# Per-slice waits on the normed activations ahead of the first weight products, with the norm's PSUM root banks chosen per norm

A Trainium2 kernel in raw Bass, reviewed for correctness before it was run.

## The reference

~~~python
import math
import jax
import jax.numpy as jnp
from jax import lax
import numpy as np
D_MODEL = 1024
BATCH = 1
SEQ = 1024
DEPTH = 2
DEC_BATCH = 8
DEC_SEQ = 4
PAST_LEN = 2048
PAGE_SIZE = 128
N_EVEN = (DEPTH + 1) // 2
N_ODD = DEPTH // 2
CONV_CH = D_MODEL // 2
CONV_W = 3
DA_HEADS = 4
DA_DIM = D_MODEL // (4 * DA_HEADS)
DA_WIDTH = 2 * DA_HEADS * DA_DIM
IN0 = 3 * CONV_CH + 3 * DA_WIDTH
ML_HEADS = 4
ML_DIM = D_MODEL // ML_HEADS
ML_CHUNK = 64
IN1 = 4 * D_MODEL + 2 * ML_HEADS
D_FF = -(-8 * D_MODEL // (3 * 256)) * 256
Q_BLOCK = 128
EPS = 1e-6
kernel_name = "hybrid_conv_diffattn_mlstm_decode_step"
def rmsnorm(x, g):
    xf = x.astype(jnp.float32)
    y = xf * lax.rsqrt(jnp.mean(xf * xf, axis=-1, keepdims=True) + EPS)
    return (y * g.astype(jnp.float32)).astype(x.dtype)
def swiglu(x, w_gu, w_down):
    gate, up = jnp.split(x @ w_gu, 2, axis=-1)
    return (jax.nn.silu(gate) * up) @ w_down
def lambda_init(layer):
    return 0.8 - 0.6 * math.exp(-0.3 * layer)
def short_conv(u, conv_w, buf):
    s = u.shape[1]
    ext = jnp.concatenate([buf.astype(u.dtype), u], axis=1)
    y = ext[:, 0:s] * conv_w[0]
    for j in range(1, CONV_W):
        y = y + ext[:, j:j + s] * conv_w[j]
    return y, ext[:, s:]
def diff_attend(q, k, v, mask, lam):
    s = jnp.einsum('bqhcd,bkhcd->bhcqk', q, k).astype(jnp.float32) * (DA_DIM ** -0.5)
    s = jnp.where(mask, s, -jnp.inf)
    p = jax.nn.softmax(s, axis=-1)
    w = p[:, :, 0] - lam * p[:, :, 1]
    return jnp.einsum('bhqk,bkhe->bqhe', w.astype(v.dtype), v)
def mixer_conv_diffattn(u, conv_buf, past_k, past_v, w_in, conv_w, lam_vec, subln_g, w_out, lam_init):
    b, s, _ = u.shape
    proj = u @ w_in
    gate_b, gate_c, xin, q, k, v = jnp.split(
        proj, [CONV_CH, 2 * CONV_CH, 3 * CONV_CH, 3 * CONV_CH + DA_WIDTH, 3 * CONV_CH + 2 * DA_WIDTH], axis=-1)
    conv_y, conv_new = short_conv(gate_c * xin, conv_w, conv_buf)
    y_conv = gate_b * conv_y
    lf = lam_vec.astype(jnp.float32)
    lam = jnp.exp(jnp.sum(lf[0] * lf[1])) - jnp.exp(jnp.sum(lf[2] * lf[3])) + lam_init
    q = q.reshape(b, s, DA_HEADS, 2, DA_DIM)
    k_rows = k.reshape(b, s, DA_HEADS, 2 * DA_DIM)
    v_rows = v.reshape(b, s, DA_HEADS, 2 * DA_DIM)
    if past_k is None:
        keys = k_rows.reshape(b, s, DA_HEADS, 2, DA_DIM)
        n_blk = s // Q_BLOCK
        q_blocks = jnp.moveaxis(q.reshape(b, n_blk, Q_BLOCK, DA_HEADS, 2, DA_DIM), 1, 0)
        k_pos = jnp.arange(s)
        def one_block(args):
            q_blk, i = args
            q_pos = i * Q_BLOCK + jnp.arange(Q_BLOCK)
            return diff_attend(q_blk, keys, v_rows, k_pos[None, :] <= q_pos[:, None], lam)
        attn = lax.map(one_block, (q_blocks, jnp.arange(n_blk)))
        attn = jnp.moveaxis(attn, 0, 1).reshape(b, s, DA_HEADS, 2 * DA_DIM)
    else:
        p = past_k.shape[1]
        keys = jnp.concatenate([past_k.astype(k_rows.dtype), k_rows], axis=1).reshape(b, p + s, DA_HEADS, 2, DA_DIM)
        vals = jnp.concatenate([past_v.astype(v_rows.dtype), v_rows], axis=1)
        mask = jnp.arange(p + s)[None, :] <= (p + jnp.arange(s))[:, None]
        attn = diff_attend(q, keys, vals, mask, lam)
    attn = rmsnorm(attn, subln_g) * (1.0 - lam_init)
    mixed = jnp.concatenate([y_conv, attn.reshape(b, s, DA_WIDTH)], axis=-1) @ w_out
    return mixed, k_rows, v_rows, conv_new
def mlstm_chunkwise(q, k, v, log_i, log_f, c0, n0, m0):
    b, s, h, dh = q.shape
    L = ML_CHUNK if s % ML_CHUNK == 0 else s
    nc = s // L
    def chunks(a):
        a = a.reshape((b, nc, L, h) + a.shape[3:])
        return jnp.moveaxis(jnp.moveaxis(a, 1, 0), 3, 2)
    tri = jnp.tril(jnp.ones((L, L), dtype=bool))
    def step(carry, xs):
        c, n, m = carry
        qi, ki, vi, li, lf = xs
        bc = jnp.cumsum(lf, axis=-1)
        mt = bc + jnp.maximum(m[..., None], lax.cummax(li - bc, axis=2))
        log_d = bc[..., :, None] - bc[..., None, :] + li[..., None, :] - mt[..., :, None]
        dmat = jnp.exp(jnp.where(tri, log_d, -jnp.inf))
        inter = jnp.exp(bc + m[..., None] - mt)
        sqk = jnp.einsum('bhtd,bhsd->bhts', qi, ki) * dmat
        num = inter[..., None] * jnp.einsum('bhtd,bhde->bhte', qi, c) + jnp.einsum('bhts,bhse->bhte', sqk, vi)
        den = inter * jnp.einsum('bhtd,bhd->bht', qi, n) + jnp.sum(sqk, axis=-1)
        h_til = num / jnp.maximum(jnp.abs(den), jnp.exp(-mt))[..., None]
        m_end = mt[..., -1]
        w_end = jnp.exp(bc[..., -1:] - bc + li - m_end[..., None])
        decay = jnp.exp(bc[..., -1] + m - m_end)
        wk = w_end[..., None] * ki
        c_new = decay[..., None, None] * c + jnp.einsum('bhsd,bhse->bhde', wk, vi)
        n_new = decay[..., None] * n + jnp.sum(wk, axis=2)
        return (c_new, n_new, m_end), h_til
    (c, n, m), hs = lax.scan(step, (c0, n0, m0), (chunks(q), chunks(k), chunks(v), chunks(log_i), chunks(log_f)))
    hs = jnp.transpose(hs, (1, 0, 3, 2, 4)).reshape(b, s, h, dh)
    return hs, c, n, m
def mixer_mlstm(u, c0, n0, m0, w_in, b_if, mh_g, w_out):
    b, s, _ = u.shape
    proj = u @ w_in
    q, k, v, o, gates = jnp.split(proj, [D_MODEL, 2 * D_MODEL, 3 * D_MODEL, 4 * D_MODEL], axis=-1)
    gates = gates.astype(jnp.float32) + b_if.astype(jnp.float32)
    log_i = gates[..., :ML_HEADS]
    log_f = jax.nn.log_sigmoid(gates[..., ML_HEADS:])
    def heads(a):
        return a.astype(jnp.float32).reshape(b, s, ML_HEADS, ML_DIM)
    h_til, c, n, m = mlstm_chunkwise(heads(q), heads(k) * (ML_DIM ** -0.5), heads(v), log_i, log_f,
                                     c0.astype(jnp.float32), n0.astype(jnp.float32), m0.astype(jnp.float32))
    hcell = jax.nn.sigmoid(heads(o)) * h_til
    hc = hcell - jnp.mean(hcell, axis=-1, keepdims=True)
    hn = hc * lax.rsqrt(jnp.mean(hc * hc, axis=-1, keepdims=True) + EPS)
    hn = hn.reshape(b, s, D_MODEL) * mh_g.astype(jnp.float32)
    return hn.astype(u.dtype) @ w_out, c, n, m
def trunk(x, state_conv, cache_k, cache_v, page_table, state_C, state_n, state_m, norms,
          w_in0, conv_w0, lam0, subln_g0, w_out0, w_in1, b_if1, mh_g1, w_out1, w_gu, w_down):
    h = x
    ks, vs, convs, cs, ns, ms = [], [], [], [], [], []
    for layer in range(DEPTH):
        j = layer // 2
        g = norms[layer]
        u = rmsnorm(h, g[0])
        if layer % 2 == 0:
            if cache_k is None:
                past_k = None
                past_v = None
            else:
                nb = page_table.shape[0]
                past_k = cache_k[j, page_table].reshape(nb, -1, DA_HEADS, 2 * DA_DIM)
                past_v = cache_v[j, page_table].reshape(nb, -1, DA_HEADS, 2 * DA_DIM)
            mix, k_rows, v_rows, conv_new = mixer_conv_diffattn(
                u, state_conv[j], past_k, past_v, w_in0[j], conv_w0[j], lam0[j], subln_g0[j], w_out0[j],
                lambda_init(layer))
            ks.append(k_rows)
            vs.append(v_rows)
            convs.append(conv_new)
        else:
            mix, c, n, m = mixer_mlstm(u, state_C[j], state_n[j], state_m[j], w_in1[j], b_if1[j], mh_g1[j], w_out1[j])
            cs.append(c)
            ns.append(n)
            ms.append(m)
        h = h + rmsnorm(mix, g[1])
        h = h + rmsnorm(swiglu(rmsnorm(h, g[2]), w_gu[layer], w_down[layer]), g[3])
    return h, jnp.stack(ks), jnp.stack(vs), jnp.stack(convs), jnp.stack(cs), jnp.stack(ns), jnp.stack(ms)
def setup_inputs(seed: int = 0) -> dict:
    key = jax.random.key(seed)
    ks = jax.random.split(key, 24)
    n_pages = PAST_LEN // PAGE_SIZE
    n_used = DEC_BATCH * n_pages
    n_phys = n_used + n_used // 4
    def nrm(k, shape, scale):
        return jax.random.normal(k, shape, jnp.float32) * scale
    return {
        'x_prompt': nrm(ks[0], (BATCH, SEQ, D_MODEL), 1.0),
        'x_sample': nrm(ks[1], (DEC_BATCH, DEC_SEQ, D_MODEL), 1.0),
        'cache_k': nrm(ks[2], (N_EVEN, n_phys, PAGE_SIZE, DA_HEADS, 2 * DA_DIM), 1.0),
        'cache_v': nrm(ks[3], (N_EVEN, n_phys, PAGE_SIZE, DA_HEADS, 2 * DA_DIM), 1.0),
        'state_conv': nrm(ks[4], (N_EVEN, DEC_BATCH, CONV_W - 1, CONV_CH), 1.0),
        'state_C': nrm(ks[5], (N_ODD, DEC_BATCH, ML_HEADS, ML_DIM, ML_DIM), ML_DIM ** -0.5),
        'state_n': nrm(ks[6], (N_ODD, DEC_BATCH, ML_HEADS, ML_DIM), 1.0),
        'state_m': nrm(ks[7], (N_ODD, DEC_BATCH, ML_HEADS), 1.0),
        'page_table': jax.random.permutation(ks[8], n_phys)[:n_used].reshape(DEC_BATCH, n_pages).astype(jnp.int32),
        'norms': 1.0 + nrm(ks[9], (DEPTH, 4, D_MODEL), 0.05),
        'w_in0': nrm(ks[10], (N_EVEN, D_MODEL, IN0), D_MODEL ** -0.5),
        'conv_w0': nrm(ks[11], (N_EVEN, CONV_W, CONV_CH), CONV_W ** -0.5),
        'lam0': nrm(ks[12], (N_EVEN, 4, DA_DIM), 0.1),
        'subln_g0': 1.0 + nrm(ks[13], (N_EVEN, 2 * DA_DIM), 0.05),
        'w_out0': nrm(ks[14], (N_EVEN, D_MODEL, D_MODEL), D_MODEL ** -0.5),
        'w_in1': nrm(ks[15], (N_ODD, D_MODEL, IN1), D_MODEL ** -0.5),
        'b_if1': jnp.concatenate([nrm(ks[16], (N_ODD, ML_HEADS), 0.1),
                                  3.0 + nrm(ks[17], (N_ODD, ML_HEADS), 0.1)], axis=-1),
        'mh_g1': 1.0 + nrm(ks[18], (N_ODD, D_MODEL), 0.05),
        'w_out1': nrm(ks[19], (N_ODD, D_MODEL, D_MODEL), D_MODEL ** -0.5),
        'w_gu': nrm(ks[20], (DEPTH, D_MODEL, 2 * D_FF), D_MODEL ** -0.5),
        'w_down': nrm(ks[21], (DEPTH, D_FF, D_MODEL), D_FF ** -0.5),
    }
def reference(x_prompt, x_sample, cache_k, cache_v, state_conv, state_C, state_n, state_m, page_table,
              norms, w_in0, conv_w0, lam0, subln_g0, w_out0, w_in1, b_if1, mh_g1, w_out1, w_gu, w_down):
    bp = x_prompt.shape[0]
    conv0 = jnp.zeros((N_EVEN, bp, CONV_W - 1, CONV_CH), x_prompt.dtype)
    c0 = jnp.zeros((N_ODD, bp, ML_HEADS, ML_DIM, ML_DIM), jnp.float32)
    n0 = jnp.zeros((N_ODD, bp, ML_HEADS, ML_DIM), jnp.float32)
    m0 = jnp.zeros((N_ODD, bp, ML_HEADS), jnp.float32)
    y_prompt, k_p, v_p, conv_p, c_p, n_p, m_p = trunk(
        x_prompt, conv0, None, None, None, c0, n0, m0, norms,
        w_in0, conv_w0, lam0, subln_g0, w_out0, w_in1, b_if1, mh_g1, w_out1, w_gu, w_down)
    y_sample, k_s, v_s, conv_s, c_s, n_s, m_s = trunk(
        x_sample, state_conv, cache_k, cache_v, page_table, state_C, state_n, state_m, norms,
        w_in0, conv_w0, lam0, subln_g0, w_out0, w_in1, b_if1, mh_g1, w_out1, w_gu, w_down)
    return (y_prompt, y_sample, k_p, v_p, conv_p, c_p, n_p, m_p, k_s, v_s, conv_s, c_s, n_s, m_s)
_drawn_inputs = setup_inputs
def setup_inputs(seed=0):
    import zlib
    import numpy as np
    out = dict(_drawn_inputs(seed))
    spreads = {}
    factors = {}
    for name, (base, spread) in spreads.items():
        noise = np.random.default_rng([zlib.crc32(name.encode()), seed]).standard_normal(out[name].shape)
        drawn = base * np.exp(spread * noise) if base else spread * noise
        out[name] = jnp.asarray(drawn.astype(out[name].dtype))
    for name, factor in factors.items():
        out[name] = (out[name] * factor).astype(out[name].dtype)
    return out
~~~

## The kernel before

This version passed the check below.

Parts that the change does not touch are left out, as marked.

~~~python
import math
from contextlib import ExitStack
import concourse.bass as bass
from concourse import mybir
F32 = mybir.dt.float32
F16 = mybir.dt.float16
I32 = mybir.dt.int32
ALU = mybir.AluOpType
ACT = mybir.ActivationFunctionType
AX = mybir.AxisListType
ds = bass.ds
P = 128
D = 1024
KD = D // P
SEQ = 1024
NB, NS = 8, 4
TS = NB * NS
T = SEQ + TS
GW = T // 3
NTT = SEQ // P + 1
CH = D // 2
HEADS = 4
HC = CH // P
PAGE = 128
NPG = 16
DFF = 2816
KF = 11
WS = 64.0
EPS = 1e-6
LAM_INIT = 0.8 - 0.6 * math.exp(0.0)
BIG = 1e30
MLD = 256
SCALE_DA = 64 ** -0.5
RING = 8
# ... lines 35 to 51 left out
def build(nc, x_p, x_s, cache_k, cache_v, state_conv, state_C, state_n, state_m, page_table, norms, w_in0,
# ... lines 53 to 55 left out
    with ctx:
        def sb(name, shape, dt=F32):
            return ctx.enter_context(nc.sbuf_tensor(name, shape, dt))
        def sem(name):
            return ctx.enter_context(nc.semaphore(name))
# ... lines 61 to 76 left out
        ps = ctx.enter_context(nc.psum_tensor("ps", [P, 8, 512], F32))
        GN = lambda layer, which: (layer * 4 + which) * KD
        GM, GS, GC = 64, 72, 73
        def rows(a, n):
            return arena[:, a:a + n, :]
        def half(region, tiles):
            return region.rearrange("p a t -> p (a t)").bitcast(F16).rearrange(
                "p (l k t) -> p l k t", l=2, k=tiles)
        def group(bank):
            return ps[:, bank:bank + 3, 0:GW]
        def flat(bank, n):
            return ps[:, bank:bank + -(-n // 512), :].rearrange("p b w -> p (b w)")[:, 0:n]
        def alone(eng):
# ... lines 90 to 118 left out
        root_done = sem("root_done")
        h_ready = sem("h_ready")
        t_ready = sem("t_ready")
        u_hi = sem("u_hi")
        u_ready = sem("u_ready")
        hid_hi = sem("hid_hi")
        hid_ready = sem("hid_ready")
# ... lines 126 to 129 left out
        outs = [0]
        def over_pairs(eng, n, body, chain=None, per=0):
            if n > 2:
                with eng.Fori(0, n // 2 - 1) as i:
                    if chain:
                        chain.enter(i, per)
                    body(i, 0, False)
                    body(i, 1, False)
                if chain:
                    chain.leave(n // 2 - 1)
            body(n // 2 - 1, 0, False)
            body(n // 2 - 1, 1, True)
        def load_tile(sp, c, r, src, kt, n=P, wait=True):
            s = c % 2
            if wait:
                sp.wait_ge(w_ready, c - 1 + 2 * r)
            alone(sp)
            sp.dma_start(w_raw[:, s, 0:kt * n].rearrange("p (k n) -> p k n", k=kt), src).then_inc(w_loaded[s], 16)
        def split_hi(act, c, r, kt, n=P, first=False):
            s = c % 2
            act.wait_ge(w_loaded[s], 16 * (c // 2 + 1) + 16 * r)
            if not first:
                act.wait_ge(mm_done, c - 1 + 2 * r)
            act.activation(w_split[:, s, 0, 0:kt * n], w_raw[:, s, 0:kt * n], ACT.Copy, scale=WS).then_inc(w_hi, 1)
        def split_lo(dve, c, r, kt, n=P):
            s = c % 2
            dve.wait_ge(w_hi, c + 1 + 2 * r)
            dve.scalar_tensor_tensor(w_split[:, s, 1, 0:kt * n], w_raw[:, s, 0:kt * n], WS,
                                     w_split[:, s, 0, 0:kt * n], ALU.mult, ALU.subtract).then_inc(w_ready, 1)
        def products(pe, c, r, x, kt, m=P, n=P, col=0, bank=None, signal=True):
            s = c % 2
            pe.wait_ge(w_ready, c + 1 + 2 * r)
            pe.wait_ge(evac[s], c // 2 + r)
            b = 3 * s if bank is None else bank
            for k in range(kt):
                for q, (wp, xp) in enumerate(((0, 0), (0, 1), (1, 0))):
                    for g in range(3):
                        ins = pe.matmul(ps[0:m, b + g, 0:GW], w_split[:, s, wp, k * n + col:k * n + col + m],
                                        x[:, xp, k, g * GW:(g + 1) * GW],
                                        start=(k == 0 and q == 0), stop=(k == kt - 1 and q == 2))
            if signal:
                ins.then_inc(mm_done, 1)
        QK, V, CXB, WO0 = 0, 8, 12, 24
        FF0 = 32
        GATES, QKVO, WO1 = FF0 + 60, FF0 + 61, FF0 + 93
        FF1 = WO1 + 8
        END = FF1 + 60
        def at(c, r):
            return c + 1 + 2 * r
        def out_of_banks(c, r):
            return c // 2 + 1 + r
        def w_cols(w, col):
            return w.rearrange("(k p) n -> p k n", p=P)[:, :, col]
        def one(ap):
            return ap.rearrange("p (a t) -> p a t", a=1)
        def add_squares(pool, n):
            for k in range(KD):
                pool.wait_ge(sq_ready, KD * n + k + 1)
                if k == 0:
                    if n:
                        pool.wait_ge(root_sum, norm_q(n - 1) + 1)
                    pool.tensor_copy(ssq, sq[k % 2]).then_inc(ssq_added, 1)
                else:
                    pool.wait_ge(ssq_added, KD * n + k)
                    pool.tensor_tensor(ssq, ssq, sq[k % 2], ALU.add).then_inc(ssq_added, 1)
        def square(act, n, k, r, src):
            if not (n == 0 and k < 2 and isinstance(r, int) and r == 0):
                act.wait_ge(ssq_added, KD * n + k - 1 + 2 * r)
            act.activation(sq[k % 2], src, ACT.Square).then_inc(sq_ready, 1)
        def tiles_of(width):
            return [(t, min(P, width - t * P)) for t in range(-(-width // P))]
        def pe_roots(pe, q, d, srcs, diag, width, bank):
            for t, w in tiles_of(width):
                for k, src in enumerate(srcs):
# ... lines 204 to 206 left out
            for t, w in tiles_of(width):
                pe.wait_ge(root_diag, d + t + 1)
                ins = pe.matmul(flat(bank, width)[:, t * P:t * P + w], ones[0:w, :], diag[0:w, t * P:t * P + w],
                                start=True, stop=True)
            ins.then_inc(root_done, 1)
        def act_roots(act, q, n):
# ... lines 213 to 219 left out
        def dve_roots(dve, chain, q, d, diag, width, eps):
# ... lines 221 to 223 left out
            x, y, z = (roots[:, i, 0:len(ts)] for i in range(3))
            ins = dve.tensor_scalar(roots[:, 0, 0:full], ps[:, 6, 0:full], eps, None, ALU.add)
            if full < len(ts):
                w = ts[-1][1]
                ins = dve.tensor_scalar(roots[0:w, 0, full:full + 1], ps[0:w, 6, full:full + 1], eps, None, ALU.add)
            ins.then_inc(root_in, 1)
            dve.wait_ge(root_in, q + 1)
            dve.wait_ge(root_out, q + 1)
            newton(dve, chain, x, y, z)
            for t, w in ts:
                dve.tensor_scalar(diag[0:w, t * P:t * P + w], ident[0:w, 0:w], z[0:w, t:t + 1], None,
                                  ALU.mult).then_inc(root_diag, 1)
            dve.wait_ge(root_done, q + 1)
        def norm_q(n):
            return HEADS + 1 + n if n else 0
        HEAD_Q, HEAD_D, SAMPLE_Q, SAMPLE_D = 1, NTT, 1 + HEADS, NTT + 8 * HEADS
        def norm_d(n):
            return SAMPLE_D + 1 + NTT * (n - 1) if n else 0
        def pe_norm(pe, n, bank):
            pe.wait_ge(ssq_added, KD * (n + 1))
            pe_roots(pe, norm_q(n), norm_d(n), [ssq], diag_row, T, bank)
        def dve_after(dve, chain, n, layer, which, m):
            dve_roots(dve, chain, norm_q(n), norm_d(n), diag_row, T, D * EPS)
            rs = flat(0, T)
            col = GN(layer, which)
            for k in range(KD):
                chain.link(dve.tensor_tensor(tmp[k % 2], ybuf[:, k, :], rs, ALU.mult))
                dve.scalar_tensor_tensor(hT[:, k, :], tmp[k % 2], gains[:, col + k:col + k + 1], hT[:, k, :],
                                         ALU.mult, ALU.add).then_inc(h_ready, 1)
        def act_before(act, n, h0, m):
            for k in range(KD):
                if n:
                    act.wait_ge(h_ready, h0 + k + 1)
                square(act, n, k, 0, hT[:, k, :])
            act_roots(act, norm_q(n), NTT)
            for k in range(KD):
                act.wait_ge(t_ready, KD * m + k + 1)
                act.activation(u[:, 0, k, :], tmp[k % 2], ACT.Copy).then_inc(u_hi, 1)
        def dve_before(dve, chain, n, layer, which, m):
            dve_roots(dve, chain, norm_q(n), norm_d(n), diag_row, T, D * EPS)
            rs = flat(3, T)
            col = GN(layer, which)
            def lo(k):
                dve.wait_ge(u_hi, KD * m + k + 1)
                dve.tensor_tensor(u[:, 1, k, :], tmp[k % 2], u[:, 0, k, :], ALU.subtract).then_inc(u_ready, 1)
            for k in range(KD):
                if k >= 2:
                    dve.wait_ge(u_ready, KD * m + k - 1)
                dve.scalar_tensor_tensor(tmp[k % 2], hT[:, k, :], gains[:, col + k:col + k + 1], rs,
                                         ALU.mult, ALU.mult).then_inc(t_ready, 1)
                if k:
                    lo(k - 1)
            lo(KD - 1)
        def act_project(act, c0, stage, kt_next):
            def tile(i, j, last):
                split_hi(act, c0 + j + 1, i, kt_next if last else KD)
                act.wait_ge(mm_done, at(c0 + j, i))
                alone(act)
                yt = ybuf[:, ds(2 * i + j, 1), :] if not isinstance(i, int) else ybuf[:, 2 * i + j:2 * i + j + 1, :]
                yt = yt.rearrange("p a (g t) -> p (a g) t", g=3)
                act.activation(yt, group(3 * ((c0 + j) % 2)), ACT.Copy,
                               scale=1 / WS).then_inc(evac[(c0 + j) % 2], 1)
                act.wait_ge(evac[(c0 + j) % 2], out_of_banks(c0 + j, i))
                act.wait_ge(ssq_added, KD * stage + j - 1 + 2 * i)
                alone(act)
                act.activation(by3(sq[j]), yt, ACT.Square).then_inc(sq_ready, 1)
            over_pairs(act, 8, tile)
        def dve_splits(dve, c0, n, kt_next):
            over_pairs(dve, n, lambda i, j, last: split_lo(dve, c0 + j + 1, i, kt_next if last else KD))
        def load_ffn(sp, c0, layer):
            for half_ in range(2):
                c = c0 + 30 * half_
                r0 = half_ * KF * P
                over_pairs(sp, 22, lambda i, j, last: load_tile(
                    sp, c + j, i, w_cols(w_gu[layer], ds(r0 + j * DFF + i * P, P)), KD))
                over_pairs(sp, 8, lambda i, j, last: load_tile(
                    sp, c + 22 + j, i, w_cols(w_down[layer, r0:r0 + KF * P, :], ds((2 * i + j) * P, P)), KF))
        def pe_ffn(pe, c0, layer, m):
            pe.wait_ge(u_ready, KD * (m + 1))
            for half_ in range(2):
                c = c0 + 30 * half_
                over_pairs(pe, 22, lambda i, j, last: products(pe, c + j, i, u, KD))
                pe.wait_ge(hid_ready, 22 * layer + 11 * (half_ + 1))
                over_pairs(pe, 8, lambda i, j, last: products(pe, c + 22 + j, i, hid, KF))
        def act_ffn(act, c0, layer, stage, more):
            for half_ in range(2):
                c, n0 = c0 + 30 * half_, 22 * layer + 11 * half_
                a, b = c % 2, (c + 1) % 2
                def gate_up(i, j, last):
                    split_hi(act, c + j + 1, i, KF if last else KD)
                    if j == 0:
                        act.wait_ge(mm_done, at(c, i))
                        act.wait_ge(evac[b], (c + 1) // 2 + i)
                        act.activation(by3(gate), group(3 * a), ACT.Silu, scale=1 / WS).then_inc(evac[a], 1)
                    else:
                        act.wait_ge(evac[b], out_of_banks(c + 1, i))
                        alone(act)
                        act.activation(hid[:, 0, ds(i, 1), :], one(hidf), ACT.Copy).then_inc(hid_hi, 1)
                over_pairs(act, 22, gate_up)
                def down(i, j, last):
                    e = c + 22 + j
                    if not last or more or half_ == 0:
                        split_hi(act, e + 1, i, KD if last else KF, n=8 if last and half_ else P)
                    yt = ybuf[:, ds(2 * i + j, 1), :].rearrange("p a (g t) -> p (a g) t", g=3)
                    if half_ == 0:
                        act.wait_ge(mm_done, at(e, i))
                        alone(act)
                        act.activation(yt, group(3 * (e % 2)), ACT.Copy, scale=1 / WS).then_inc(evac[e % 2], 1)
                    else:
# ... lines 333 to 335 left out
                        act.activation(by3(sq[j]), yt, ACT.Square).then_inc(sq_ready, 1)
                over_pairs(act, 8, down)
        def dve_ffn(dve, c0, layer, more):
            for half_ in range(2):
                c, n0 = c0 + 30 * half_, 22 * layer + 11 * half_
                a, b = c % 2, (c + 1) % 2
                def gate_up(i, j, last):
                    split_lo(dve, c + j + 1, i, KF if last else KD)
                    if j == 0:
                        return
                    dve.wait_ge(mm_done, at(c + 1, i))
                    dve.wait_ge(evac[a], out_of_banks(c, i))
# ... lines 348 to 355 left out
                over_pairs(dve, 22, gate_up)
                def down(i, j, last):
                    e = c + 22 + j
                    if not last or more or half_ == 0:
# ... lines 360 to 438 left out
        def act_proj0(act, chain):
            def qk(i, j, last):
                split_hi(act, QK + j + 1, i, KD)
                if j == 0:
                    act.wait_ge(mm_done, at(QK, i))
                    alone(act)
                    act.activation(qT[:, ds(i, 1), :].rearrange("p a (g t) -> p (a g) t", g=3), group(0), ACT.Copy,
                                   scale=1 / WS).then_inc(evac[0], 1)
            over_pairs(act, 8, qk)
            def v(i, j, last):
                split_hi(act, V + j + 1, i, KD)
                if j == 0:
# ... lines 451 to 468 left out
        def dve_proj0(dve, chain):
            def qk(i, j, last):
                split_lo(dve, QK + j + 1, i, KD)
                if j:
                    dve.wait_ge(mm_done, at(QK + 1, i))
                    dve.tensor_scalar(kT[:, ds(i, 1), :].rearrange("p a (g t) -> p (a g) t", g=3), group(3), 1 / WS,
                                      None, ALU.mult).then_inc(evac[1], 1)
            over_pairs(dve, 8, qk)
            def v(i, j, last):
                split_lo(dve, V + j + 1, i, KD)
                if j:
                    dve.wait_ge(mm_done, at(V + 1, i))
                    dve.tensor_scalar(vT[:, ds(2 * i + 1, 1), :].rearrange("p a (g t) -> p (a g) t", g=3), group(3),
                                      1 / WS, None, ALU.mult).then_inc(evac[1], 1)
            over_pairs(dve, 4, v)
            per = 2 * 7
# ... lines 485 to 630 left out
        def dve_heads(dve, chain):
            per = 16 * 2 + 8 * 3 + 4
            with dve.Fori(0, HEADS) as h:
# ... lines 634 to 659 left out
                dve_roots(dve, chain, HEAD_Q + h, HEAD_D + 8 * h, diag_h, SEQ, P * EPS)
                dve.tensor_tensor(normed_h, att, flat(4, SEQ), ALU.mult).then_inc(at_ready, 1)
                dve.wait_ge(mix_hi, h + 1)
                dve.scalar_tensor_tensor(mix[:, 1, ds(HC + h, 1), 0:SEQ], one(normed_h), gains[:, GS:GS + 1],
# ... lines 664 to 682 left out
        PT_A, PT_B = 8, NPG + 1 - 8
        def pe_samples(pe):
# ... lines 685 to 688 left out
            with pe.Fori(0, NB // 2) as i:
# ... lines 690 to 707 left out
                def key_scores(f):
# ... lines 709 to 719 left out
                    ins.then_inc(kp_used, 1)
                def weights_t(b, half_):
                    pe.wait_ge(exps, 10 * i + 5 * (b + 1))
                    bank7(2 + 2 * b + half_)
# ... lines 724 to 738 left out
                def values(b, between):
                    pe.wait_ge(misc7_ev, 8 * i + 5 + 2 * b)
                    pe.wait_ge(o_ev, 2 * i + b)
                    for p in range(NPG):
                        f = (2 + b) * NPG + p
                        page_ready(f)
                        pe.matmul(ps[0:TS, 6, :], probs_t[b][:, p * TS:(p + 1) * TS], ring[:, f % RING, :],
                                  start=(p == 0), stop=False).then_inc(page_used, 1)
                        if p in between:
                            between[p]()
                    pe.matmul(ps[0:TS, 6, :], probs_t[b][0:TS, NPG * TS:(NPG + 1) * TS],
                              kv_s_nat[:, 1, :, :].rearrange("p h e -> p (h e)"), start=False,
                              stop=True).then_inc(o_done, 1)
                for b in range(2):
                    own(b)
# ... lines 754 to 793 left out
        def dve_samples(dve, chain):
# ... lines 795 to 802 left out
            with dve.Fori(0, NB // 2) as i:
# ... lines 804 to 806 left out
                def bank_max(b, j):
                    dve.wait_ge(kp_used, 2 * NPG * i + NPG * b + 4 * j + 4)
                    ins = dve.tensor_reduce(sm_max[b][:, j:j + 1], ps[0:TS, 2 + j, :], AX.X, ALU.max)
                    if j == 3:
                        chain.link(ins)
                        chain.link(dve.tensor_reduce(sm_max[b][:, 0:1], sm_max[b], AX.X, ALU.max))
                        dve.tensor_scalar(sm_neg[b], sm_max[b][:, 0:1], -SCALE_DA, None, ALU.mult).then_inc(
                            max_ready, 1)
                def weights_t(b, half_):
                    bank7_done(2 + 2 * b + half_)
                    if half_ == 0:
# ... lines 818 to 823 left out
                def out(b):
# ... lines 825 to 830 left out
                    else:
                        dve.wait_ge(misc7_t, 8 * i)
                    dve.tensor_scalar(o_nat, ps[0:TS, 6, :], sm_rl[b], None, ALU.mult).then_inc(o_ev, 1)
                def out_t(b):
                    bank7_done(6 + b)
# ... lines 836 to 875 left out
            t = arena[:, 27, 0:P]
            dve.tensor_tensor(t, arena[:, 24, 0:P], flat(4, P), ALU.mult).then_inc(at_ready, 1)
            dve.wait_ge(mix_hi, HEADS + 1)
            dve.scalar_tensor_tensor(mix[:, 1, HC:KD, SEQ:T], t.rearrange("p (h t) -> p h t", h=HEADS),
# ... lines 880 to 898 left out
        CSL = 4
# ... lines 900 to 904 left out
        n_nat = hT[0:1 + NB, 7, 640:896]
        r = lambda k: arena[0:HEADS, k, :]
        li, fx, fa, fe, fl, bc, aa, we, mt = (r(16 + k) for k in range(9))
        acol = sb("acol", [P, 3, NTT, HEADS])
# ... lines 909 to 921 left out
        spill = nc.dram_tensor("h_spill", (P, KD, T), F32, kind="Internal").ap()
# ... lines 923 to 931 left out
                                                                             "sd_ready", "qi_ready"))
        up_done, state_ready, num_done = sem("up_done"), sem("state_ready"), sem("num_done")
        cs_loaded, nc_ready, wkb_ready = [sem(f"cs_loaded{i}") for i in range(CSL)], sem("nc_ready"), sem("wkb_ready")
        inter_done = sem("inter_done")
        ups_done, cs_ready, cs_stored = sem("ups_done"), sem("cs_ready"), [sem("cs_stored0"), sem("cs_stored1")]
        state_stored, n_made, n_t = sem("state_stored"), sem("n_made"), sem("n_t")
        n_ev, n_stored = sem("n_ev"), sem("n_stored")
        hc_ready = sem("hc_ready")
        stat_ready = sem("stat_ready")
        mr_in, mr_out = sem("mr_in"), sem("mr_out")
        hs_ready = sem("hs_ready")
        hs_t = sem("hs_t")
        hn_hi, hn_half, hn_done = sem("hn_hi"), sem("hn_half"), sem("hn_done")
        def chunks(row):
            return row[:, 0:SEQ].rearrange("p (c t) -> p c t", t=P)
        def samples(row):
            return row[:, SEQ:T].rearrange("p (b t) -> p b t", b=NB)
        def pe_gates(pe):
            pe.wait_ge(u_ready, KD * 3)
            pe.wait_ge(evac[1], GATES // 2)
            products(pe, GATES, 0, u, KD, m=HEADS, n=8, col=0, bank=0, signal=False)
            products(pe, GATES, 0, u, KD, m=HEADS, n=8, col=HEADS, bank=3)
            pe.wait_ge(evac[0], GATES // 2 + 1)
            pe.wait_ge(rows_ready, 1)
            for k, src in enumerate((aa, we, e_row)):
                for c in range(NTT):
                    w = P if c < NTT - 1 else TS
                    ins = pe.transpose(ps[0:w, 6, (k * NTT + c) * HEADS:(k * NTT + c + 1) * HEADS],
                                       src[:, c * P:c * P + w], ident[0:HEADS, 0:HEADS])
            ins.then_inc(col_t, 1)
        def act_gates(act, chain):
            split_hi(act, QKVO, 0, KD)
            act.wait_ge(mm_done, GATES + 1)
            act.wait_ge(bif_loaded, 16)
            act.activation(by3(li), ps[0:HEADS, 0:3, 0:GW], ACT.Identity, scale=1 / WS, bias=b_if[:, 0:1])
            act.activation(by3(fx), ps[0:HEADS, 3:6, 0:GW], ACT.Identity, scale=1 / WS,
                           bias=b_if[:, 1:2]).then_inc(evac[0], 1)
            act.wait_ge(r_dve, 1)
            chain.link(act.activation(fe, fa, ACT.Exp, scale=-1.0))
# ... lines 971 to 976 left out
        def dve_gates(dve, chain):
# ... lines 978 to 984 left out
            chain.mark(dve.memset(hT[:, 6, 0:2 * 288], 0.0))
            dve.wait_ge(evac[0], GATES // 2 + 1)
            dve.scalar_tensor_tensor(fa, fx, -1.0, fx, ALU.mult, ALU.max).then_inc(r_dve, 1)
            chain.link(dve.tensor_scalar(mt, fx, 0.0, None, ALU.min))
            dve.wait_ge(r_act, 1)
            chain.link(dve.tensor_tensor(fl, mt, fl, ALU.subtract))
# ... lines 991 to 1090 left out
        def pe_mlstm(pe):
            with pe.Fori(0, HEADS) as h:
# ... lines 1093 to 1099 left out
                for src, bank in ((m_row, 0), (i_row, 3)):
# ... lines 1101 to 1103 left out
                    ins.then_inc(bc_t, 1)
                pe.matmul(ps[:, 6, 0:16], sel_h[:, :], decay[:, :], start=True, stop=True).then_inc(bc_t, 1)
                def tokens(t, src, bank, done):
                    for tt in range(2 * t, min(2 * t + 2, NTT)):
                        w = P if tt < NTT - 1 else TS
# ... lines 1109 to 1140 left out
                def numerators(c):
# ... lines 1142 to 1150 left out
                    for k in range(2 if c else 0):
                        pe.matmul(o, q1[:, k, c * P:(c + 1) * P], state[c % 2][:, k, :], start=(k == 0), stop=False)
                    pe.matmul(o, sd[:, c * P:(c + 1) * P], vn[:, c, :], start=(c == 0), stop=True).then_inc(
                        num_done, 1)
                update(0)
# ... lines 1156 to 1189 left out
        def dve_mlstm(dve, chain):
            per = 3 * NTT + 2 * 4 + NB + 1
            with dve.Fori(0, HEADS) as h:
# ... lines 1193 to 1235 left out
                dve.tensor_tensor(sd[0:TS, SEQ:SEQ + TS], ps[0:TS, 2, 0:TS], dec[0:TS, SEQ:SEQ + TS],
                                  ALU.mult).then_inc(sd_ready, 1)
                def outputs(c, bank):
                    w = P if c < NTT - 1 else TS
                    den, d_, r_ = ps[0:w, bank, MLD:MLD + 1], den_[0:w, :], rec_[c % 2][0:w, :]
# ... lines 1241 to 1245 left out
                def normed(c0, c1, w, n):
                    dve.wait_ge(stat_ready, NTT * h + c1)
                    x, y, z = (roots[0:w, i, c0:c1] for i in range(3))
                    dve.tensor_scalar(x, sqs[0:w, c0:c1], MLD * EPS, None, ALU.add).then_inc(mr_in, 1)
                    dve.wait_ge(mr_in, 2 * h + n + 1)
                    dve.wait_ge(mr_out, 2 * h + n + 1)
# ... lines 1252 to 1275 left out
                for b in range(NB):
# ... lines 1277 to 1280 left out
                    dve.wait_ge(kn_ev, 5 * h + 5)
                    dve.tensor_scalar(wk_b[b % 2], wk[0:TS, 8, :], bmask[:, b:b + 1], None, ALU.mult).then_inc(
                        wkb_ready, 1)
                    dve.wait_ge(ups_done, NB * h + b + 1)
# ... lines 1285 to 1309 left out
        def _(sp):
# ... lines 1311 to 1327 left out
            sp.dma_start(b_if[:, :], b_if1.rearrange("a (g h) -> h (a g)", g=2),
                         allow_slow_non_contiguous=True).then_inc(bif_loaded, 16)
            sp.dma_start(m_prev[:, 8:16], state_m.rearrange("a b h -> h (a b)"),
                         allow_slow_non_contiguous=True).then_inc(m0_loaded, 16)
            q_k = lambda i, j: w_cols(w_in0[0], ds(3 * CH + j * CH + i * P, P))
            load_tile(sp, QK, 0, q_k(0, 0), KD, wait=False)
            load_tile(sp, QK + 1, 0, q_k(0, 1), KD, wait=False)
            with sp.Fori(1, HEADS) as i:
                for j in range(2):
# ... lines 1337 to 1366 left out
        def _(pool):
# ... lines 1368 to 1414 left out
            for n in (1, 2, 3, 4):
                add_squares(pool, n)
            pool.wait_ge(h_ready, 2 * KD)
            pool.dma_start(spill, hT[:, :, :]).then_inc(spilled, 16)
            pool.wait_ge(r_dve, 2)
            pool.dma_start(m_p.rearrange("a b h -> h (a b)"), m_out[:, 0:1],
                           allow_slow_non_contiguous=True).then_inc(m_stored, 16)
            pool.dma_start(m_s.rearrange("a b h -> h (a b)"), m_out[:, 1:1 + NB],
                           allow_slow_non_contiguous=True).then_inc(m_stored, 16)
            pool.wait_ge(rows_ready, 1)
            with pool.Fori(0, HEADS) as h:
# ... lines 1426 to 1460 left out
        def _(act):
# ... lines 1462 to 1479 left out
            act_before(act, 2, 0, 1)
            act_ffn(act, FF0, 0, 3, True)
            act_roots(act, norm_q(3), NTT)
            act_before(act, 4, KD, 2)
            act_gates(act, chain)
            act_mlstm(act, chain)
            act_project(act, WO1, 5, KD)
            act_roots(act, norm_q(5), NTT)
            act_before(act, 6, 2 * KD, 3)
            act_ffn(act, FF1, 1, 7, False)
            act_roots(act, norm_q(7), NTT)
            for tt in range(0, NTT, 2):
                w = P if tt < NTT - 1 else TS
                act.wait_ge(y_t, tt + 1)
                act.activation(arena[0:w, tt, 0:D], flat(2 * (tt % 3), 1024)[0:w, :], ACT.Copy).then_inc(y_ev[0], 1)
        @block.vector
        def _(dve):
# ... lines 1497 to 1504 left out
            t = ps[:, 7, :]
            dve.tensor_scalar(gains[:, 0:64], t[:, 0:64], math.sqrt(D), None, ALU.mult)
            dve.tensor_scalar(gains[:, GM:GM + 8], t[:, 64:72], math.sqrt(MLD), None, ALU.mult)
            dve.tensor_scalar(gains[:, GS:GS + 1], t[:, 72:73], math.sqrt(P) * (1 - LAM_INIT), None, ALU.mult)
            dve.tensor_copy(gains[:, GC:GC + 12], t[:, 73:85])
            dve.tensor_copy(nT[:, :, :, :].rearrange("p b h k -> p (b h k)"), t[:, 128:192])
            chain.link(dve.tensor_copy(stT[:, :, :].rearrange("p k n -> p (k n)"), t[:, 256:320]))
            dve.wait_ge(misc_ev, 1)
            chain.link(dve.scalar_tensor_tensor(neg_lam, lam_e[:, 1:2], -LAM_INIT, lam_e[:, 0:1], ALU.add,
                                                ALU.subtract))
            split_lo(dve, QK, 0, KD)
            for tt in range(1, NTT, 2):
                dve.wait_ge(x_t, tt + 1)
                dve.tensor_copy(hT[:, :, tt * P:(tt + 1) * P],
                                flat(2 * (tt % 3), 1024).rearrange("p (k t) -> p k t", t=P)).then_inc(x_ev[1], 1)
            dve_before(dve, chain, 0, 0, 0, 0)
            dve.wait_ge(const_ready, 1)
            dve_proj0(dve, chain)
            dve.wait_ge(conv_t, 1)
            dve.tensor_copy(conv_nat[:, :], ps[0:2 + 2 * NB, 7, :]).then_inc(conv_ev, 1)
            dve_heads(dve, chain)
            dve_samples(dve, chain)
            dve_splits(dve, WO0, 8, KD)
            dve_after(dve, chain, 1, 0, 1, 0)
            dve_before(dve, chain, 2, 0, 2, 1)
            dve_ffn(dve, FF0, 0, True)
            dve_after(dve, chain, 3, 0, 3, 1)
            dve_before(dve, chain, 4, 1, 0, 2)
            dve_gates(dve, chain)
            dve_mlstm(dve, chain)
            dve_splits(dve, WO1, 8, KD)
            dve.wait_ge(restored, 16)
            dve_after(dve, chain, 5, 1, 1, 2)
            dve_before(dve, chain, 6, 1, 2, 3)
            dve_ffn(dve, FF1, 1, False)
            dve_after(dve, chain, 7, 1, 3, 3)
            for tt in range(1, NTT, 2):
                dve.wait_ge(y_t, tt + 1)
                dve.tensor_copy(arena[:, tt, 0:D], flat(2 * (tt % 3), 1024)).then_inc(y_ev[1], 1)
        @block.tensor
        def _(pe):
            pe.wait_ge(const_ready, 1)
            pe.wait_ge(gain_loaded, 96)
            pe.transpose(ps[:, 7, 0:85], gains_nat, ident[0:85, 0:85])
            pe.transpose(ps[:, 7, 128:192], n_rows, ident[0:64, 0:64])
            for k in range(HC):
                ins = pe.transpose(ps[:, 7, 256 + 2 * NB * k:256 + 2 * NB * (k + 1)], sc_nat[:, k * P:(k + 1) * P],
                                   ident[0:2 * NB, 0:2 * NB])
            ins.then_inc(misc_t, 1)
            for tt in range(NTT):
                w = P if tt < NTT - 1 else TS
                pe.wait_ge(x_loaded[tt], 16)
                if tt >= 3:
                    pe.wait_ge(x_ev[(tt - 3) % 2], (tt - 3) // 2 + 1)
                for k in range(KD):
                    ins = pe.transpose(flat(2 * (tt % 3), 1024)[:, k * P:k * P + w],
                                       arena[0:w, tt, k * P:(k + 1) * P], ident[0:w, 0:w])
                ins.then_inc(x_t, 1)
            pe_norm(pe, 0, 3)
            pe.wait_ge(u_ready, KD)
            over_pairs(pe, 8, lambda i, j, last: products(pe, QK + j, i, u, KD))
            over_pairs(pe, 4, lambda i, j, last: products(pe, V + j, i, u, KD))
            with pe.Fori(0, 2) as i:
                for m in range(6):
                    products(pe, CXB + m, 3 * i, u, KD)
            pe.wait_ge(evac[0], WO0 // 2)
            pe.wait_ge(evac[1], WO0 // 2)
            pe.wait_ge(mix_ready, HEADS)
            for k in range(HC):
                ins = pe.transpose(ps[0:2 + 2 * NB, 7, k * P:(k + 1) * P], conv_new[:, k, :], ident[:, :])
            ins.then_inc(conv_t, 1)
            pe.wait_ge(conv_ev, 1)
            pe_heads(pe)
            pe_samples(pe)
            pe.wait_ge(mix_ready, HEADS + 1)
            over_pairs(pe, 8, lambda i, j, last: products(pe, WO0 + j, i, mix, KD))
            pe_norm(pe, 1, 0)
            pe_norm(pe, 2, 3)
            pe_ffn(pe, FF0, 0, 1)
            pe_norm(pe, 3, 0)
            pe_norm(pe, 4, 3)
            pe_gates(pe)
            pe_mlstm(pe)
            pe.wait_ge(hn_done, HEADS)
            over_pairs(pe, 8, lambda i, j, last: products(pe, WO1 + j, i, hn, KD))
            pe_norm(pe, 5, 0)
            pe_norm(pe, 6, 3)
            pe_ffn(pe, FF1, 1, 3)
            pe_norm(pe, 7, 0)
            pe.wait_ge(h_ready, 4 * KD)
            for tt in range(NTT):
                w = P if tt < NTT - 1 else TS
                if tt >= 3:
                    pe.wait_ge(y_ev[(tt - 3) % 2], (tt - 3) // 2 + 1)
                for k in range(KD):
                    ins = pe.transpose(flat(2 * (tt % 3), 1024)[0:w, k * P:(k + 1) * P], hT[:, k, tt * P:tt * P + w],
                                       ident[:, :])
                ins.then_inc(y_t, 1)
INS = ["x_prompt", "x_sample", "cache_k", "cache_v", "state_conv", "state_C", "state_n", "state_m", "page_table",
       "norms", "w_in0", "conv_w0", "lam0", "subln_g0", "w_out0", "w_in1", "b_if1", "mh_g1", "w_out1", "w_gu", "w_down"]
OUTS = [(1, SEQ, D), (NB, NS, D), (1, 1, SEQ, HEADS, P), (1, 1, SEQ, HEADS, P), (1, 1, 2, CH),
        (1, 1, HEADS, MLD, MLD), (1, 1, HEADS, MLD), (1, 1, HEADS), (1, NB, NS, HEADS, P), (1, NB, NS, HEADS, P),
        (1, NB, 2, CH), (1, NB, HEADS, MLD, MLD), (1, NB, HEADS, MLD), (1, NB, HEADS)]
def kernel(**inputs):
    import numpy as np
    import concourse.bacc as bacc
    from concourse.bass_utils import run_bass_kernel_spmd
    nc = bacc.Bacc("TRN2", target_bir_lowering=False, num_devices=1,
                   dynamic_dma_scratch_size=4096)
    arrays, args = {}, []
    for name in INS:
        a = np.ascontiguousarray(inputs[name])
        arrays[f"in_{name}"] = a
        args.append(nc.dram_tensor(f"in_{name}", a.shape, mybir.dt.from_np(a.dtype), kind="ExternalInput").ap())
    for i, shape in enumerate(OUTS):
        args.append(nc.dram_tensor(f"out_{i}", shape, F32, kind="ExternalOutput").ap())
    build(nc, *args)
    r = run_bass_kernel_spmd(nc, [arrays], core_ids=[0])
    return tuple(r.results[0][f"out_{i}"] for i in range(len(OUTS)))
~~~

## The change

The change lets TensorE begin the first projection after a pre-norm as soon as each 128-row slice of `u` has been split, instead of waiting for all eight slices. `products` gains a `made` argument that waits on `u_ready` slice by slice. Because VectorE may still be reading the broadcast norm factors from PSUM at that point, `root_bank(n)` puts them in the three banks that the first tile does not write. `pe_norm` also takes an `h_ready` wait, so that a new set of roots follows the residual update before it.

~~~diff
--- before.py
+++ after.py
@@ -155,14 +155,16 @@
             s = c % 2
             dve.wait_ge(w_hi, c + 1 + 2 * r)
             dve.scalar_tensor_tensor(w_split[:, s, 1, 0:kt * n], w_raw[:, s, 0:kt * n], WS,
                                      w_split[:, s, 0, 0:kt * n], ALU.mult, ALU.subtract).then_inc(w_ready, 1)
-        def products(pe, c, r, x, kt, m=P, n=P, col=0, bank=None, signal=True):
+        def products(pe, c, r, x, kt, m=P, n=P, col=0, bank=None, signal=True, made=None):
             s = c % 2
             pe.wait_ge(w_ready, c + 1 + 2 * r)
             pe.wait_ge(evac[s], c // 2 + r)
             b = 3 * s if bank is None else bank
             for k in range(kt):
+                if made is not None:
+                    pe.wait_ge(u_ready, KD * made + k + 1)
                 for q, (wp, xp) in enumerate(((0, 0), (0, 1), (1, 0))):
                     for g in range(3):
                         ins = pe.matmul(ps[0:m, b + g, 0:GW], w_split[:, s, wp, k * n + col:k * n + col + m],
                                         x[:, xp, k, g * GW:(g + 1) * GW],
@@ -238,14 +240,18 @@
             return HEADS + 1 + n if n else 0
         HEAD_Q, HEAD_D, SAMPLE_Q, SAMPLE_D = 1, NTT, 1 + HEADS, NTT + 8 * HEADS
         def norm_d(n):
             return SAMPLE_D + 1 + NTT * (n - 1) if n else 0
-        def pe_norm(pe, n, bank):
+        def pe_norm(pe, n):
             pe.wait_ge(ssq_added, KD * (n + 1))
-            pe_roots(pe, norm_q(n), norm_d(n), [ssq], diag_row, T, bank)
-        def dve_after(dve, chain, n, layer, which, m):
+            if n:
+                pe.wait_ge(h_ready, KD * ((n + 1) // 2))
+            pe_roots(pe, norm_q(n), norm_d(n), [ssq], diag_row, T, root_bank(n))
+        def root_bank(n):
+            return (0, 3)[n % 2 == 0] if n < 5 else (0, 3)[n % 2]
+        def dve_after(dve, chain, n, layer, which):
             dve_roots(dve, chain, norm_q(n), norm_d(n), diag_row, T, D * EPS)
-            rs = flat(0, T)
+            rs = flat(root_bank(n), T)
             col = GN(layer, which)
             for k in range(KD):
                 chain.link(dve.tensor_tensor(tmp[k % 2], ybuf[:, k, :], rs, ALU.mult))
                 dve.scalar_tensor_tensor(hT[:, k, :], tmp[k % 2], gains[:, col + k:col + k + 1], hT[:, k, :],
@@ -260,9 +266,9 @@
                 act.wait_ge(t_ready, KD * m + k + 1)
                 act.activation(u[:, 0, k, :], tmp[k % 2], ACT.Copy).then_inc(u_hi, 1)
         def dve_before(dve, chain, n, layer, which, m):
             dve_roots(dve, chain, norm_q(n), norm_d(n), diag_row, T, D * EPS)
-            rs = flat(3, T)
+            rs = flat(root_bank(n), T)
             col = GN(layer, which)
             def lo(k):
                 dve.wait_ge(u_hi, KD * m + k + 1)
                 dve.tensor_tensor(u[:, 1, k, :], tmp[k % 2], u[:, 0, k, :], ALU.subtract).then_inc(u_ready, 1)
@@ -298,12 +304,12 @@
                     sp, c + j, i, w_cols(w_gu[layer], ds(r0 + j * DFF + i * P, P)), KD))
                 over_pairs(sp, 8, lambda i, j, last: load_tile(
                     sp, c + 22 + j, i, w_cols(w_down[layer, r0:r0 + KF * P, :], ds((2 * i + j) * P, P)), KF))
         def pe_ffn(pe, c0, layer, m):
-            pe.wait_ge(u_ready, KD * (m + 1))
             for half_ in range(2):
                 c = c0 + 30 * half_
-                over_pairs(pe, 22, lambda i, j, last: products(pe, c + j, i, u, KD))
+                over_pairs(pe, 22, lambda i, j, last: products(pe, c + j, i, u, KD,
+                                                               made=m if half_ == 0 and not last else None))
                 pe.wait_ge(hid_ready, 22 * layer + 11 * (half_ + 1))
                 over_pairs(pe, 8, lambda i, j, last: products(pe, c + 22 + j, i, hid, KF))
         def act_ffn(act, c0, layer, stage, more):
             for half_ in range(2):
@@ -946,11 +952,10 @@
             return row[:, 0:SEQ].rearrange("p (c t) -> p c t", t=P)
         def samples(row):
             return row[:, SEQ:T].rearrange("p (b t) -> p b t", b=NB)
         def pe_gates(pe):
-            pe.wait_ge(u_ready, KD * 3)
+            products(pe, GATES, 0, u, KD, m=HEADS, n=8, col=0, bank=0, signal=False, made=2)
             pe.wait_ge(evac[1], GATES // 2)
-            products(pe, GATES, 0, u, KD, m=HEADS, n=8, col=0, bank=0, signal=False)
             products(pe, GATES, 0, u, KD, m=HEADS, n=8, col=HEADS, bank=3)
             pe.wait_ge(evac[0], GATES // 2 + 1)
             pe.wait_ge(rows_ready, 1)
             for k, src in enumerate((aa, we, e_row)):
@@ -1524,21 +1529,21 @@
             dve.tensor_copy(conv_nat[:, :], ps[0:2 + 2 * NB, 7, :]).then_inc(conv_ev, 1)
             dve_heads(dve, chain)
             dve_samples(dve, chain)
             dve_splits(dve, WO0, 8, KD)
-            dve_after(dve, chain, 1, 0, 1, 0)
+            dve_after(dve, chain, 1, 0, 1)
             dve_before(dve, chain, 2, 0, 2, 1)
             dve_ffn(dve, FF0, 0, True)
-            dve_after(dve, chain, 3, 0, 3, 1)
+            dve_after(dve, chain, 3, 0, 3)
             dve_before(dve, chain, 4, 1, 0, 2)
             dve_gates(dve, chain)
             dve_mlstm(dve, chain)
             dve_splits(dve, WO1, 8, KD)
             dve.wait_ge(restored, 16)
-            dve_after(dve, chain, 5, 1, 1, 2)
+            dve_after(dve, chain, 5, 1, 1)
             dve_before(dve, chain, 6, 1, 2, 3)
             dve_ffn(dve, FF1, 1, False)
-            dve_after(dve, chain, 7, 1, 3, 3)
+            dve_after(dve, chain, 7, 1, 3)
             for tt in range(1, NTT, 2):
                 dve.wait_ge(y_t, tt + 1)
                 dve.tensor_copy(arena[:, tt, 0:D], flat(2 * (tt % 3), 1024)).then_inc(y_ev[1], 1)
         @block.tensor
@@ -1559,11 +1564,10 @@
                 for k in range(KD):
                     ins = pe.transpose(flat(2 * (tt % 3), 1024)[:, k * P:k * P + w],
                                        arena[0:w, tt, k * P:(k + 1) * P], ident[0:w, 0:w])
                 ins.then_inc(x_t, 1)
-            pe_norm(pe, 0, 3)
-            pe.wait_ge(u_ready, KD)
-            over_pairs(pe, 8, lambda i, j, last: products(pe, QK + j, i, u, KD))
+            pe_norm(pe, 0)
+            over_pairs(pe, 8, lambda i, j, last: products(pe, QK + j, i, u, KD, made=None if last else 0))
             over_pairs(pe, 4, lambda i, j, last: products(pe, V + j, i, u, KD))
             with pe.Fori(0, 2) as i:
                 for m in range(6):
                     products(pe, CXB + m, 3 * i, u, KD)
@@ -1577,21 +1581,21 @@
             pe_heads(pe)
             pe_samples(pe)
             pe.wait_ge(mix_ready, HEADS + 1)
             over_pairs(pe, 8, lambda i, j, last: products(pe, WO0 + j, i, mix, KD))
-            pe_norm(pe, 1, 0)
-            pe_norm(pe, 2, 3)
+            pe_norm(pe, 1)
+            pe_norm(pe, 2)
             pe_ffn(pe, FF0, 0, 1)
-            pe_norm(pe, 3, 0)
-            pe_norm(pe, 4, 3)
+            pe_norm(pe, 3)
+            pe_norm(pe, 4)
             pe_gates(pe)
             pe_mlstm(pe)
             pe.wait_ge(hn_done, HEADS)
             over_pairs(pe, 8, lambda i, j, last: products(pe, WO1 + j, i, hn, KD))
-            pe_norm(pe, 5, 0)
-            pe_norm(pe, 6, 3)
+            pe_norm(pe, 5)
+            pe_norm(pe, 6)
             pe_ffn(pe, FF1, 1, 3)
-            pe_norm(pe, 7, 0)
+            pe_norm(pe, 7)
             pe.wait_ge(h_ready, 4 * KD)
             for tt in range(NTT):
                 w = P if tt < NTT - 1 else TS
                 if tt >= 3:
~~~

## The check

The check is the build for the chip, then a run in the instruction-level simulator with its race detector on. The run must end, and the outputs must be finite and agree with the reference within bounds. The ways it can end:

A. it passes
B. a data race: two accesses to the same memory (SBUF, PSUM or DRAM) that nothing orders, a PSUM bank conflict among them
C. a semaphore race: a wait that different increments can meet, or an increment or clear that is not ordered with a wait and can change what the wait sees
D. deadlock or hang: instructions wait on each other for ever, whether the build finds the cycle, the simulator stops, or the run times out
E. NaN or inf turns up in an output or on the way
F. wrong values: finite, but they differ from the reference by more than the check allows
G. a read of memory that was never written or still holds another tile's data, or an access out of bounds
H. the build refuses the kernel: no space, an operand or instruction that the hardware rules do not allow, or a check of the builder such as low-precision accumulation
I. the chip stops the program with an error

## The review, before the run

**Slice waits, `u`.** `dve_before` increments `u_ready` once per slice, after `dve.wait_ge(u_hi, KD * m + k + 1)`. One increment of `u_ready` therefore covers both the hi half (ScalarE) and the lo half (VectorE). `products` waits for `KD * made + k + 1` before slice k. The values of `made` (0, 1, 2, 3) match the `m` of norms 0, 2, 4 and 6. Only VectorE increments `u_ready`, in order. Later loop trips find the wait already met. Safe.

**Root banks against the first tile.** `flat(bank, 1056)` covers three banks.
- QK = 0 is even, so the first tile writes banks 0-2. Norm 0 has its roots in banks 3-5.
- FF0 = 32 is even, so it writes banks 0-2. Norm 2 is in 3-5.
- GATES = 92 uses `bank=0` first. Norm 4 is in 3-5.
- FF1 = 133 is odd, so it writes banks 3-5. `root_bank(6)` is 0.

The first tile waits for all eight slices by its end, so the second tile reaches the root banks only after VectorE's last `rs` read. Safe.

**Old contents of the root banks.** Norm 5 now goes to bank 3, norm 6 to bank 0 and norm 7 to bank 3. `pe.wait_ge(ssq_added, KD * (n + 1))` comes after the squares, and the squares come after the evacuation of both bank groups. Norm 6's squares need all of `h_ready` from `dve_after(5)`, so that call's reads of bank 3 have ended. Safe.

**`pe_gates`.** The `evac[1]` wait moved behind the bank-0 products but still precedes the bank-3 ones. Safe.

**The new wait in `pe_norm`, the least trusted place.** The line is `pe.wait_ge(h_ready, KD * ((n + 1) // 2))` for n > 0. In the code shown, `h_ready` rises only in `dve_after`, by 8 per call, for norms 1, 3, 5 and 7. Other waits agree that nothing else raises it:
- `act_before(act, 2, 0, 1)` expects values 1-8 from the first call.
- `act_before(act, 4, KD, 2)` expects 9-16.
- The final transposes wait for `4 * KD`.

| n | wait | `h_ready` available before this norm's roots |
|---|---|---|
| 1 | 8 | 0 |
| 2 | 8 | 8 |
| 3 | 16 | 8 |
| 4 | 16 | 16 |
| 5 | 24 | 16 |
| 6 | 24 | 24 |
| 7 | 32 | 24 |

Even norms are right. Every odd norm asks for the increments of its own `dve_after`. For n = 1, `dve_after` starts with `dve_roots(dve, chain, norm_q(n), ...)`, where norm_q(1) = 6. That call ends in `dve.wait_ge(root_done, q + 1)`. `root_done` is incremented only in `pe_roots`, which TensorE calls after the `h_ready` wait. TensorE waits for `h_ready` >= 8 while it is 0. VectorE cannot add the first increment until TensorE has produced the roots.

No other engine can break the cycle. ScalarE's `act_roots` serves the same roots, GpSimd has moved on to squares for norm 2, and those squares need `h_ready` too. The head and sample roots call `pe_roots` through other paths and do not raise `h_ready`. The count that would fit is `n // 2`.

**What happens before that point.** Norm 0 skips the new wait under `if n:`. QK, V, CXB, the heads, the samples and WO0 run as before, apart from the QK slice waits cleared above. No race, bad value or operand change precedes the stall. The dropped `m` argument of `dve_after` was unused in its body, and all four calls were updated.

Chances: A 2%, B 2%, C 1%, D 93%, E 0.5%, F 0.5%, G 0.5%, H 0.5%, I 0%.

Forecast: D

## The result

The version deadlocked.

~~~text
DeadlockException: Deadlock detected!
simulate(): machine quiescent with 43 timeline(s) still parked — deadlock:
  core 0 I-1599: parked on SemWait { wait: SyncWait { sync_type: semaphore, id: 103, ant_name: Some("w_ready"), wait_mode: sem_ge_reg, wait_value: None, wait_reg: Some("SP_tmp_1596") }, receive_overhead_ns: 0 }
  core 0 I-2168: parked on SemWait { wait: SyncWait { sync_type: semaphore, id: 126, ant_name: Some("sq_ready"), wait_mode: sem_ge_imm, wait_value: Some(17), wait_reg: None }, receive_overhead_ns: 8 }
  core 0 I-3052: parked on SemWait { wait: SyncWait { sync_type: semaphore, id: 129, ant_name: Some("root_in"), wait_mode: sem_ge_imm, wait_value: Some(7), wait_reg: None }, receive_overhead_ns: 8 }
  core 0 I-3054: parked on DeviceAcquire { device: Engine { engine: Activation, component: WAIT_STAGE }, role: OTHER, parts: DeviceParts { mask: 65535, mode: 0 } }
  core 0 I-5175: parked on SemWait { wait: SyncWait { sync_type: semaphore, id: 128, ant_name: Some("root_sum"), wait_mode: sem_ge_imm, wait_value: Some(7), wait_reg: None }, receive_overhead_ns: 7 }
  core 0 I-5176: parked on DeviceAcquire { device: Engine { engine: DVE, component: WAIT_STAGE }, role: OTHER, parts: DeviceParts { mask: 65535, mode: 0 } }
  core 0 I-5178: parked on DeviceAcquire { device: Engine { engine: DVE, component: WAIT_STAGE }, role: OTHER, parts: DeviceParts { mask: 65535, mode: 0 } }
  core 0 I-8913: parked on DeviceAcquire { device: Engine { engine: PE, component: WAIT_STAGE }, role: OTHER, parts: DeviceParts { mask: 65535, mode: 0 } }
  core 0 I-8913: parked on SemWait { wait: SyncWait { sync_type: semaphore, id: 133, ant_name: Some("h_ready"), wait_mode: sem_ge_imm, wait_value: Some(8), wait_reg: None }, receive_overhead_ns: 29 }
  core 0 I-8914: parked on DeviceAcquire { device: Engine { engine: PE, component: WAIT_STAGE }, role: OTHER, parts: DeviceParts { mask: 65535, mode: 0 } }
  core 0 I-8915: parked on DeviceAcquire { device: Engine { engine: PE, component: WAIT_STAGE }, role: OTHER, parts: DeviceParts { mask: 65535, mode: 0 } }
  core 0 I-8916: parked on DeviceAcquire { device: Engine { engine: PE, component: WAIT_STAGE }, role: OTHER, parts: DeviceParts { mask: 65535, mode: 0 } }
  core 0 I-8917: parked on DeviceAcquire { device: Engine { engine: PE, component: WAIT_STAGE }, role: OTHER, parts: DeviceParts { mask: 65535, mode: 0 } }
  core 0 I-8918: parked on DeviceAcquire { device: Engine { engine: PE, component: WAIT_STAGE }, role: OTHER, parts: DeviceParts { mask: 65535, mode: 0 } }
[cut]
~~~

## The repair

A later version passed the same check. Against the failing version:

~~~diff
--- before.py
+++ after.py
@@ -237,20 +237,18 @@
                                   ALU.mult).then_inc(root_diag, 1)
             dve.wait_ge(root_done, q + 1)
         def norm_q(n):
             return HEADS + 1 + n if n else 0
         HEAD_Q, HEAD_D, SAMPLE_Q, SAMPLE_D = 1, NTT, 1 + HEADS, NTT + 8 * HEADS
         def norm_d(n):
             return SAMPLE_D + 1 + NTT * (n - 1) if n else 0
         def pe_norm(pe, n):
             pe.wait_ge(ssq_added, KD * (n + 1))
-            if n:
-                pe.wait_ge(h_ready, KD * ((n + 1) // 2))
             pe_roots(pe, norm_q(n), norm_d(n), [ssq], diag_row, T, root_bank(n))
         def root_bank(n):
             return (0, 3)[n % 2 == 0] if n < 5 else (0, 3)[n % 2]
         def dve_after(dve, chain, n, layer, which):
             dve_roots(dve, chain, norm_q(n), norm_d(n), diag_row, T, D * EPS)
             rs = flat(root_bank(n), T)
             col = GN(layer, which)
             for k in range(KD):
                 chain.link(dve.tensor_tensor(tmp[k % 2], ybuf[:, k, :], rs, ALU.mult))
~~~

## Why

**The fault.** The change adds these lines to `pe_norm`:

`if n:`
`pe.wait_ge(h_ready, KD * ((n + 1) // 2))`

With `KD` = 8, norm 1 asks for `h_ready` >= 8. In the code shown, `h_ready` rises only in `dve_after`, by 8 per call. Its first call is `dve_after(dve, chain, 1, 0, 1)`, the consumer of norm 1's roots. The wait therefore asks for increments that can only follow the work it holds back.

**Code order.**
- TensorE, the waiter: after the WO0 products comes `pe_norm(pe, 1)`. It waits for `ssq_added`, then `h_ready`, and only then calls `pe_roots`.
- VectorE, the holder: after `dve_splits(dve, WO0, 8, KD)` it enters `dve_after` for norm 1. Its first statement is `dve_roots(...)`. The loop with `.then_inc(h_ready, 1)` comes after that.

TensorE waits for VectorE's eight increments, and VectorE waits for the roots that TensorE has not begun.

**The tool's numbers.** I-8913, beside parked PE entries, waits for `h_ready` at 8. That value alone fits both n = 1 and n = 2. The others settle it.
- `norm_q(1)` = 4 + 1 + 1 = 6, so waits of the form q + 1 are 7. I-5175 waits for `root_sum` at 7 and I-3052 for `root_in` at 7. The DVE and Activation entries printed after them fit `dve_roots` and `act_roots` for norm 1. Norm 2 would give 8.
- I-2168 waits for `sq_ready` at 17 = 8·2 + 0 + 1. This is GpSimd in `add_squares` for n = 2, k = 0. It has finished norm 1's sums, so `ssq_added` was no obstacle. The seventeenth square comes from `act_before(act, 2, 0, 1)`, which first needs `h_ready`.
- I-1599, SP's wait on `w_ready`, is downstream: VectorE makes no more splits while it is parked.

Lines of `pe_roots` and `dve_roots` are left out above. That `pe_roots` raises `root_sum` and that `dve_roots` waits for it is inferred.

**The repair.** It deletes the two lines and nothing else, and the version passes. This cures the fault, because TensorE no longer waits for VectorE's increments before the roots, and it is safe, because the order the wait was meant to give already exists. In `act_before`, `act.wait_ge(h_ready, h0 + k + 1)` precedes each square of norms 2, 4 and 6. Those squares feed `sq_ready` and then `ssq_added`, and `pe_norm` still waits for `KD * (n + 1)` of the latter. For an odd norm, the preceding residual update lies further back in the same chain. Norm 1 has no update before it.

The `made` waits, `root_bank`, the move in `pe_gates` and the dropped `m` argument all stay, so none of them caused the stall.

**Not settled.** Norms 3, 5 and 7 ask for 16, 24 and 32 where 8, 16 and 24 can have arrived. By the same arithmetic each would stall, but the run never got there. A count of `KD * (n // 2)` would also fit (not run). The tool's list is cut, so not all 43 parked timelines can be read.

## On a chip

Yes, by the code: the engines would wait on the same semaphores and the kernel would never finish. The Trainium skill's page "Debugging Trainium Hangs" names an unsatisfiable set of semaphore waits as a cause of kernel hangs, which end in an execute timeout. No chip run is shown.

## The review in hindsight

The review was right in both letter and cause. The deciding step was the table that set each wait's value against the increments available before that norm's roots: "| 1 | 8 | 0 |". It then followed the holder to "VectorE cannot add the first increment until TensorE has produced the roots". It also checked from other waits that nothing else raises `h_ready`, and it foresaw GpSimd held at norm 2's squares, which matches `sq_ready` at 17.

It argued from `dve.wait_ge(root_done, q + 1)`, which does end `dve_roots`. VectorE stopped earlier, at `root_sum` 7, by inference on a line of that call left out above; the cycle is the same. It offered `n // 2` as the fitting count. It noted for norm 6 that the squares already need `h_ready`, but did not say that, with that count, `ssq_added` implies the order for every norm, which is why the repair could drop the wait entirely.

## What to carry to other kernels

When a wait is added to a helper that several stages share, tabulate its value for every call beside the increments that can have happened by then, first call included. A formula that is right for every second call, as here, still deadlocks at the first call where it asks for more than can have arrived. Check that the increments are not produced by a consumer of the work behind the wait, and whether an existing wait already carries the order, since the repair here was a deletion.
